# A change to a kernel

A Trainium2 kernel in Tile. Each change is traced through the code before it is run; then its result is given, and at the end why.

## The inputs

From the reference program:

~~~python
D_MODEL = 1024
BATCH = 1
SEQ = 1024
DEPTH = 2
CTX_LEN = 256
GRID_W = 64
N_MIXERS = 3
MIXER_POOL = 0
MIXER_ATTN = 1
MIXER_RET = 2
POOL_WINDOWS = (2, 4, 8, 16)
POOL_GROUP = D_MODEL // 4
ATTN_HEADS = 8
ATTN_KV_HEADS = 2
ATTN_HEAD_DIM = D_MODEL // ATTN_HEADS
ATTN_GROUP = ATTN_HEADS // ATTN_KV_HEADS
Q_BLOCK = 128
ROPE_THETA = 10000.0
RET_HEADS = 4
RET_DK = D_MODEL // RET_HEADS
RET_DV = 2 * D_MODEL // RET_HEADS
RET_CHUNK = 128
D_FF = 2816
CONV_WIDTH = 3
EPS = 1e-6
kernel_name = 'hybrid_pool_gqa_retention_convffn_dit'
_drawn_inputs = setup_inputs
def setup_inputs(seed: int = 0) -> dict:
    key = jax.random.key(seed)
    ks = jax.random.split(key, 22)
    n_pool, n_attn, n_ret = _layer_counts()
    d = D_MODEL
    def nrm(k, shape):
        return jax.random.normal(k, shape, jnp.float32)
    def w(k, shape, fan_in, gain=1.0):
        return nrm(k, shape) * (gain * fan_in ** -0.5)
    def ones_noise(k, shape):
        return 1.0 + 0.05 * nrm(k, shape)
    decay_base = jnp.asarray(np.log(2.0 ** (5 + np.arange(RET_HEADS)) - 1.0).astype(np.float32))
    return {
        'x': nrm(ks[0], (BATCH, SEQ, d)),
        'c': nrm(ks[1], (BATCH, d)),
        'ctx': nrm(ks[2], (BATCH, CTX_LEN, d)),
        'c_ctx': nrm(ks[3], (d,)),
        'ada_w': w(ks[4], (DEPTH, d, 6 * d), d, 0.5),
        'ada_b': 0.01 * nrm(ks[5], (DEPTH, 6 * d)),
        'norm_w': ones_noise(ks[6], (DEPTH, 2, d)),
        'pool_w': w(ks[7], (n_pool, 4, POOL_GROUP, POOL_GROUP), POOL_GROUP),
        'pool_b': 0.01 * nrm(ks[8], (n_pool, d)),
        'pool_scale': ones_noise(ks[9], (n_pool, d)),
        'attn_w_qkv': w(ks[10], (n_attn, d, (ATTN_HEADS + 2 * ATTN_KV_HEADS) * ATTN_HEAD_DIM), d),
        'attn_q_gain': ones_noise(ks[11], (n_attn, ATTN_HEAD_DIM)),
        'attn_k_gain': ones_noise(ks[12], (n_attn, ATTN_HEAD_DIM)),
        'attn_w_o': w(ks[13], (n_attn, ATTN_HEADS * ATTN_HEAD_DIM, d), ATTN_HEADS * ATTN_HEAD_DIM),
        'ret_w_in': w(ks[14], (n_ret, d, 2 * RET_HEADS * RET_DK + 2 * RET_HEADS * RET_DV), d),
        'ret_decay_logit': decay_base[None, None, :] + 0.1 * nrm(ks[15], (n_ret, 2, RET_HEADS)),
        'ret_gn_w': ones_noise(ks[16], (n_ret, RET_HEADS * RET_DV)),
        'ret_w_out': w(ks[17], (n_ret, RET_HEADS * RET_DV, d), RET_HEADS * RET_DV),
        'ffn_w_up': w(ks[18], (DEPTH, d, 2 * D_FF), d),
        'ffn_conv_w': w(ks[19], (DEPTH, CONV_WIDTH, 2 * D_FF), CONV_WIDTH),
        'ffn_conv_b': 0.01 * nrm(ks[20], (DEPTH, 2 * D_FF)),
        'ffn_w_down': w(ks[21], (DEPTH, D_FF, d), D_FF),
    }
def setup_inputs(seed=0):
    import zlib
    import numpy as np
    out = dict(_drawn_inputs(seed))
    spreads = {}
    factors = {'ctx': 8.0,
     'c_ctx': 3.441,
     'ada_b': 3.839,
     'pool_b': 8.0,
     'pool_scale': 3.914,
     'attn_q_gain': 8.0,
     'attn_k_gain': 8.0,
     'ffn_conv_b': 8.0}
    for name, (base, spread) in spreads.items():
        noise = np.random.default_rng([zlib.crc32(name.encode()), seed]).standard_normal(out[name].shape)
        drawn = base * np.exp(spread * noise) if base else spread * noise
        out[name] = __import__('jax').numpy.asarray(drawn.astype(out[name].dtype))
    for name, factor in factors.items():
        out[name] = (out[name] * factor).astype(out[name].dtype)
    return out
~~~

## The kernel

This version passes the check below. Parts that the changes do not touch are left out, as marked.

~~~python
from contextlib import ExitStack
import numpy as np
import concourse.bass as bass
import concourse.tile as tile
from concourse import mybir
from concourse.masks import make_identity
from concourse._compat import with_exitstack
F32 = mybir.dt.float32
F32R = mybir.dt.float32r
AF = mybir.ActivationFunctionType
ALU = mybir.AluOpType
AX = mybir.AxisListType
PSUM = bass.MemoryType.PSUM
DRAM = bass.MemoryType.DRAM
P = 128
D = 1024
KT = D // P
LAT = 1024
CTX = 256
TOK = LAT + CTX
NT = TOK // P
NLT = LAT // P
# ... lines 23 to 31 left out
SEGS = ((0, LAT), (LAT, CTX))
# ... lines 33 to 39 left out
def _rope_table():
    pos = np.arange(LAT)
# ... lines 42 to 47 left out
def _band_table():
# ... lines 49 to 51 left out
    for g, w in enumerate(WINDOWS):
# ... lines 53 to 64 left out
def backbone(ctx: ExitStack, tc: tile.TileContext, io, out: bass.AP):
# ... lines 66 to 70 left out
    x1_d = dram.tile([TOK, D], F32, name="x1_d")
    x2_d = dram.tile([LAT, D], F32, name="x2_d")
    g0_d = [dram.tile([P, TOK], F32, name=f"g0_d{j}") for j in range(NJ)]
    sg0_d = [dram.tile([2, P, LAT], F32, name=f"sg0_d{f}") for f in range(NJ // 2)]
    tw0_d = [dram.tile([2, P, D], F32, name=f"tw0_d{f}") for f in range(NJ // 2)]
    row_d = dram.tile([4, D], F32, name="row_d")
    nc.alloc_sbuf_tensor("arena", [P, HEAP * 256], F32)
    arena0 = nc.sbuf_base - HEAP * 1024
    cp = ctx.enter_context(tc.tile_pool(name="const", bufs=1))
    pp = ctx.enter_context(tc.tile_pool(name="psum", bufs=1, space=PSUM))
    ident = cp.tile([P, P], F32, name="ident")
    ones = cp.tile([P, 2, 32], F32, name="ones")
    c_t = cp.tile([P, KT, 32], F32, name="c_t")
# ... lines 84 to 86 left out
    mod = cp.tile([P, 2, 6, 2, KT], F32, name="mod")
    eps = cp.tile([P, 1], F32, name="eps")
    pick = cp.tile([P, 2, 4], F32R, name="pick")
    part = cp.tile([P, 6], F32, name="part")
# ... lines 91 to 94 left out
    psum = pp.tile([P, 8 * 512], F32, name="psum")
    def at(kb, *shape, r=False):
        n, o = int(np.prod(shape)), int(round(kb * 1024))
        key = o, n, r
        if key not in placed:
            placed[key] = nc.alloc_sbuf_tensor_at(
                f"a{o}_{n}{'r' if r else ''}", [P, n], F32R if r else F32, offset=arena0 + o).ap()
        v = placed[key]
# ... lines 103 to 107 left out
    class Ring:
        def __init__(self, items):
            self.items, self.n = list(items), 0
        def __call__(self):
            self.n += 1
            return self.items[(self.n - 1) % len(self.items)]
    def bank(b):
        return psum[:, b * 512 : (b + 1) * 512]
    tm_lat, tm_ctx = at(TM, NLT, D), at(TM + 4 * NLT, NT - NLT, D)
    def tm(i, *cut):
        v = tm_lat[:, i] if i < NLT else tm_ctx[:, i - NLT]
        return v[:, cut[0] : cut[1]] if cut else v
    def tm_pair(i):
        return tm_lat[:, i : i + 2] if i < NLT else tm_ctx
    make_identity(nc, ident)
    nc.vector.memset(eps, EPS)
# ... lines 124 to 126 left out
    nc.gpsimd.memset(c_t, 0.0)
    def split(hi, lo, src, lo_eng=None):
        nc.scalar.copy(hi, src)
        (lo_eng or nc.gpsimd).tensor_tensor(out=lo, in0=src, in1=hi.bitcast(F32), op=ALU.subtract)
    def mm3(ps, lh, ll, rh, rl, first, last, shared=False):
        nc.tensor.matmul(ps, lh, rh, start=first, stop=False, skip_group_check=shared)
        nc.tensor.matmul(ps, lh, rl, start=False, stop=False, skip_group_check=shared)
        nc.tensor.matmul(ps, ll, rh, start=False, stop=last, skip_group_check=shared)
    def rstd_a(ss, n_mean, r):
        nc.scalar.activation(r, ss, AF.Sqrt, scale=1.0 / n_mean, bias=eps)
    def rstd_b(ss, n_mean, m, r, t):
        nc.vector.tensor_scalar(out=m, in0=ss, scalar1=1.0 / n_mean, scalar2=EPS, op0=ALU.mult, op1=ALU.add)
        nc.vector.reciprocal(r, r)
        nc.vector.scalar_tensor_tensor(out=t, in0=m, scalar=-0.5, in1=r, op0=ALU.mult, op1=ALU.mult)
        nc.vector.tensor_tensor(out=t, in0=t, in1=r, op=ALU.mult)
        nc.vector.scalar_tensor_tensor(out=r, in0=t, scalar=1.5, in1=r, op0=ALU.add, op1=ALU.mult)
    def rstd_from(ss, n_mean, m, r, t):
        rstd_a(ss, n_mean, r)
        rstd_b(ss, n_mean, m, r, t)
    todo = []
    def on(t, *fns):
        for fn in fns:
            todo.append((t, len(todo), fn))
    raw = Ring(at(160 + 4 * q, D) for q in range(4))
    dts = [(at(10 * k, TOK, r=True), at(10 * k + 5, TOK, r=True)) for k in range(KT)]
    pwl = [(at(o, 4, 2, 256, r=True), at(o + 8, 4, 2, 256, r=True)) for o in (80, 120)]
    pwr = at(144, 4, 2, 256)
    bands = [at(112 + 2.125 * v, BAND) for v in range(3)]
    scaled = [at(112 + 2.125 * (3 + i), BAND) for i in range(NT)]
    edges = at(139.75, EDGE)
    rcc, r0 = (at(157 + 0.5 * q, P) for q in range(2))
    gateb, gates, poolb = (at(153 + q, 256) for q in range(3))
    r1, rc = at(152, P), [at(152.5 + 0.5 * q, P) for q in range(4)]
    arow0 = Ring(at(158 + q, 256) for q in range(2))
    mixrow = [at(96 + 4 * s, D) for s in range(2)]
    junk2 = at(144, D)
    xh2 = [at(o, D) for o in (112, 116, 124, 100, 96, 136, 140, 148, 104, 108)]
    ys = Ring(at(o, D) for o in (148, 136))
    one = Ring(bank(b) for b in range(7))
    idg = ident.rearrange("p (g r) -> p r g", g=4)
    for q in range(2):
        nc.vector.tensor_tensor(out=pick[:, q], in0=idg[:, q], in1=idg[:, 2 + q], op=ALU.add)
    nc.vector.tensor_reduce(out=part[:, 0:4], in_=idg[:, 0:4], axis=AX.X, op=ALU.add)
    nc.vector.tensor_tensor(out=part[:, 4:5], in0=part[:, 2:3], in1=part[:, 3:4], op=ALU.add)
    nc.vector.tensor_tensor(out=part[:, 5:6], in0=part[:, 0:1], in1=part[:, 1:2], op=ALU.add)
    nc.vector.tensor_tensor(out=part[:, 5:6], in0=part[:, 5:6], in1=part[:, 4:5], op=ALU.subtract)
    def row_parts(x, hi, y, to):
        nc.scalar.copy(hi, x)
        nc.vector.tensor_scalar(out=y, in0=hi.bitcast(F32), scalar1=part[:, 5:6], scalar2=None, op0=ALU.mult)
        nc.vector.scalar_tensor_tensor(out=to, in0=x, scalar=part[:, 4:5], in1=y, op0=ALU.mult, op1=ALU.add)
    def row_mm(ps, src, s, first, groups=range(4)):
        for g in groups:
            nc.tensor.matmul(ps[:, g * 256 : (g + 1) * 256], pick[:, s, g : g + 1].broadcast_to([P, P]), src,
                             start=first, stop=True)
    for i in range(NT):
        src = x_in[i * P : (i + 1) * P] if i < NLT else ctx_in[(i - NLT) * P : (i - NLT + 1) * P]
        nc.sync.dma_start(tm(i), src)
        if i == 2:
            nc.sync.dma_start(bands[0], io["band"][:, 0:BAND])
            nc.sync.dma_start(edges, io["band"][:, BAND : BAND + EDGE])
        if i == 0:
            nc.sync.dma_start(rcc[0:8], io["c"].rearrange("b (k p) -> (b k) p", p=P))
            nc.sync.dma_start(rcc[8:16], io["c_ctx"].rearrange("(k p) -> k p", p=P))
    def rows_load():
        nc.sync.dma_start(r0[0:48], ada_b_rows(io, 0))
        nc.sync.dma_start(r0[48:80], io["norm_w"].rearrange("l s (k p) -> (l s k) p", p=P))
    def group_load(n):
        dst, src, c = ((poolb, io["pool_b"], 0), (gateb, io["ada_b"], 2 * D), (gates, io["pool_scale"], 0))[n // 4]
        g = n % 4
        row = src[0:1, c + g * 256 : c + (g + 1) * 256]
        nc.sync.dma_start(dst[32 * g : 32 * g + 32], row.partition_broadcast(32).rearrange("p a b -> p (a b)"))
    def rows_load2():
        nc.sync.dma_start(r1[0:48], ada_b_rows(io, 1))
        for l in range(2):
            nc.sync.dma_start(rc[2 * l][0:88], io["ffn_conv_w"][l, 0:2].rearrange("t (k p) -> (t k) p", p=P))
            nc.sync.dma_start(rc[2 * l + 1][0:44], io["ffn_conv_w"][l, 2].rearrange("(k p) -> k p", p=P))
            nc.sync.dma_start(rc[2 * l + 1][44:88], io["ffn_conv_b"][l].rearrange("(k p) -> k p", p=P))
        nc.sync.dma_start(gain[:, 0], io["attn_q_gain"].partition_broadcast(P).rearrange("p a b -> p (a b)"))
        nc.sync.dma_start(gain[:, 1], io["attn_k_gain"].partition_broadcast(P).rearrange("p a b -> p (a b)"))
# ... lines 206 to 208 left out
    def queue(key, kb, fn):
        loads.append((tenant.get(kb), fn))
        tenant[kb] = key
    def pump(key=None):
        used.add(key)
        while loads and loads[0][0] in used:
            loads.pop(0)[1]()
    def queue_ada(n, kb):
        def fn():
            u, k = units0[n // KT], n % KT
            loaded[n] = at(kb, D)
            nc.sync.dma_start(loaded[n], ada_w[0, k * P : (k + 1) * P, u * D : (u + 1) * D])
        queue(n, kb, fn)
    def pw_in():
        for g in range(4):
            nc.sync.dma_start(pwr[:, g], io["pool_w"][0, g].rearrange("(k p) c -> p k c", p=P))
    adab = [cols[:, 16:64], cols[:, 112:160]]
    normw = cols[:, 64:96].rearrange("p (l s k) -> p l s k", l=2, s=2)
    def rows_in(src, a, b):
        pt, n = one(), b - a
        nc.tensor.transpose(pt[:, 0:n], src[0:n], ident[0:n, 0:n])
        nc.vector.tensor_copy(cols[:, a:b], pt[:, 0:n])
    def silu_c():
        for q in range(4):
            nc.scalar.activation(c_t[:, :, q], cols[:, 8 * (q % 2) : 8 * (q % 2) + 8], AF.Silu)
    def rows_in2():
# ... lines 235 to 238 left out
        nc.scalar.copy(cols[:, 112:160], pt[:, 0:48])
        for l in range(2):
            nc.scalar.copy(conv[l], pt[:, 64 + 176 * l : 240 + 176 * l].rearrange("p (t k) -> p t k", t=4))
    def to_row(src, n, r, ps, stg):
        nc.tensor.transpose(ps[0 : n * KT, 0:P], src, ident)
# ... lines 244 to 247 left out
    def ada_mm(n):
        wt, k, ps = loaded.pop(n), n % KT, bank(7)[:, 0:256]
        for j in range(4):
            nc.tensor.matmul(
                ps[32 * j : 32 * j + 32], c_t[:, k, :], wt[:, j * 256 : (j + 1) * 256],
                start=k == 0, stop=k == KT - 1, tile_position=(0, 32 * j))
        pump(n)
# ... lines 255 to 258 left out
    def ada_row(row=None, on_act=False):
        row = arow0() if row is None else row
        if on_act:
            nc.scalar.copy(row, bank(7)[:, 0:256])
# ... lines 263 to 266 left out
    def ada_turn(u, pt):
        ptv = turned_rows(arows.pop(), pt)
        bias = adab[0][:, u * 8 : u * 8 + 8].rearrange("p (j b) -> p b j", b=2)
        for s in range(2):
            nc.vector.tensor_tensor(
                out=mod[:, 0, u, s].rearrange("p (j b) -> p b j", b=2), in0=ptv[:, :, :, s], in1=bias, op=ALU.add)
    def scale_cols(l, sub, streams):
        for s in range(streams):
            m = mod[:, l, 3 * sub + 1, s]
            nc.vector.scalar_tensor_tensor(
                out=m, in0=m, scalar=1.0, in1=normw[:, l, sub], op0=ALU.add, op1=ALU.mult)
    ss, mm_, rs, tt_ = (st[:, q, 0:NT] for q in range(4))
    def square(i, out_, on_act):
        if on_act:
            nc.scalar.activation(out_, tm(i), AF.Square, accum_out=ss[:, i : i + 1])
        else:
            nc.vector.scalar_tensor_tensor(
                out=out_, in0=tm(i), scalar=1.0, in1=tm(i), op0=ALU.mult, op1=ALU.mult, accum_out=ss[:, i : i + 1])
    def rstd_of(a, b):
        rstd_from(ss[:, a:b], D, mm_[:, a:b], rs[:, a:b], tt_[:, a:b])
    def make_bands():
        o = 0
        for v in (1, 2):
            eng = nc.vector if v == 1 else nc.gpsimd
            eng.tensor_copy(bands[v], bands[0])
            for g, w in enumerate(WINDOWS):
                n = w // 2 if v == 1 else w // 2 - 1
                q = BOFF[g] + (w // 2 - 1 if v == 1 else P)
                if n:
                    eng.tensor_copy(bands[v][:, q : q + n], edges[:, o : o + n])
                o += n
    def scale_band(i):
        v = 1 if i in (0, NLT) else 2 if i in (NLT - 1, NT - 1) else 0
        nc.vector.tensor_scalar(out=scaled[i], in0=bands[v], scalar1=rs[:, i : i + 1], scalar2=1.0,
                                op0=ALU.mult, op1=ALU.mult)
    def window(kt, o, n):
        g = kt // 2
        w = WINDOWS[g]
        so, sn = next((a, m) for a, m in SEGS if a <= o < a + m)
        tiles = list(range(o // P, (o + n) // P))
        tiles += [i for i in (tiles[0] - 1, tiles[-1] + 1) if so <= i * P < so + sn]
        parts = []
        for i in tiles:
            first = i * P - w // 2 + 1
# ... lines 311 to 354 stand in the diff
        for s in range(2):
            sh = mod[:, 0, 0, s]
            for g, w in enumerate(WINDOWS):
                k2 = slice(2 * g, 2 * g + 2)
                nc.vector.tensor_scalar(out=zs[:, k2, s], in0=sh[:, k2], scalar1=float(w), scalar2=1.0 / w,
                                        op0=ALU.mult, op1=ALU.mult)
            nc.vector.tensor_tensor(out=zs[:, :, s], in0=zs[:, :, s], in1=sh, op=ALU.subtract)
        nc.vector.tensor_copy(zs[:, :, 2:4], zs[:, :, 0:2])
    def shift_b(ps):
        for b in range(2):
            for g in range(4):
                nc.tensor.matmul(ps[32 * g : 32 * g + 32, 0:256], zs[:, 2 * g + b], pwr[:, g, b],
                                 start=b == 0, stop=b == 1, tile_position=(0, 32 * g))
        nc.vector.tensor_tensor(out=row_x, in0=ps[:, 0:256], in1=poolb, op=ALU.add)
        row_parts(row_x, row_hi, row_y, bias_t)
    def square2(i):
        square(i, junk2, True)
    def keep(i):
        nc.sync.dma_start(x1_d[i * P : (i + 1) * P], tm(i))
    def norm2(i, on_act=False):
        if on_act:
            nc.scalar.activation(xh2[i], tm(i), AF.Copy, scale=rs[:, i : i + 1])
# ... lines 377 to 383 stand in the diff
    for n in range(5 * KT):
        queue_ada(n, slots[n])
        if n == 1:
            loads.append((None, rows_load))
        if n == 7:
# ... lines 389 to 438 stand in the diff
    hfr = Ring(at(120 + q, CTX) for q in range(4))
    def h2_at(o, k):
        return tuple(h[k // (KT // 2)][:, k % (KT // 2)] if o == 512 else h[:, k] for h in h2[o])
    T3 = 0.648
    def hl(kb, *shape):
        n = int(np.prod(shape)) / 256
        return at(kb, *shape, r=True), at(kb + n, *shape, r=True)
    def play(pe, acts):
        acts = sorted(acts, key=lambda a: a[0])
        t = n = 0
        for dur, fn in pe:
            while n < len(acts) and acts[n][0] <= t + 1e-6:
                acts[n][1]()
                n += 1
            fn()
            t += dur
        for _, fn in acts[n:]:
            fn()
    def span(pe):
        return sum(d for d, _ in pe)
    NH2, HC = NJ // 2, 512
    def tt2(o, x, y, op):
        return lambda: nc.vector.tensor_tensor(out=o, in0=x, in1=y, op=op)
    def sums_load(src, dst):
        nc.sync.dma_start(dst.rearrange("p a b -> p (a b)"), src)
    def kept(dst, wa, wb):
        return [lambda q=q, w=w: nc.sync.dma_start(dst[q], w.rearrange("p a b -> p (a b)")) for q, w in enumerate((wa, wb))]
    def units_sums(dst, wa, wb, swap=False):
        (a11, a21), (a12, a22) = ((w[:, swap], w[:, 1 - swap]) for w in (wa, wb))
        return [tt2(a22, a21, a22, ALU.add), tt2(a21, a11, a21, ALU.subtract), tt2(a11, a22, a11, ALU.subtract),
                tt2(a12, a12, a11, ALU.subtract)], kept(dst, wa, wb)
    def weights_sums(dst, wa, wb):
        b11, b12, b21, b22 = wa[:, 0], wa[:, 1], wb[:, 0], wb[:, 1]
        return [tt2(b11, b12, b11, ALU.subtract), tt2(b12, b22, b12, ALU.subtract), tt2(b22, b22, b11, ALU.subtract),
                tt2(b21, b21, b22, ALU.subtract)], kept(dst, wa, wb)
    def side_sums(w_dn, g_d, tw_d, sg_d, swap):
        r = [([w_dn[f], w_dn[f + NH2]], lambda wa, wb, f=f: weights_sums(tw_d[f], wa, wb)) for f in range(NH2)]
        u = [([g_d[f][:, 0:LAT], g_d[f + NH2][:, 0:LAT]], lambda wa, wb, f=f: units_sums(sg_d[f], wa, wb, swap)) for f in range(NH2)]
        return r[:-1] + u + r[-1:]
    HK = KT // 2
    last = NJ - 1
    co = LAT
# ... lines 481 to 487 left out
    slots = [(at(o, HK, P, r=True), at(o + 2, HK, P, r=True)) for o in (152, 156, 80, 84, 88, 92, 120, 124, 208, 212)]
# ... lines 489 to 491 left out
    place = {(j, op): slots[((0, 1, 8, 9), (2, 3, 4, 5))[j][n]] for j in range(2) for n, op in enumerate(PLAIN)}
    place.update({(j, op): slots[(8 * (j - 2) + n) % 10] for j in range(2, NJ) for n, op in enumerate(OPS)})
    sfa, sfb = at(128, HK, P), at(130, HK, P)
    s1c0, vsum0, rsum0 = [at(52, 512), at(132, 512)], at(48, 512), at(50, 512)
    cs0, csc = (at(32, LAT), at(36, LAT)), (at(134, CTX), at(135, CTX))
    cs_early = at(112, LAT), at(116, LAT)
    wr0 = {}
    def w0_load(j):
        for part in range(2):
            wr0[j, part] = at(raw_kb[2 * (j % 2) + part], KT, P)
            c = part * DFF + j * P
            nc.sync.dma_start(wr0[j, part], w_up0[:, :, c : c + P])
    def w0_make(j, op):
# ... lines 505 to 508 left out
        src = {"a11": a11, "a12": a12, "a21": a21, "a22": a22, "s1": sfa, "s2": sfb, "s3": sfa, "s4": sfb}[op]
        if op == "s2":
            tt(sfa, a21, a22, ALU.add)
            tt(sfb, sfa, a11, ALU.subtract)
        elif op == "s3":
            tt(sfa, a11, a21, ALU.subtract)
        elif op == "s4":
            tt(sfb, a12, sfb, ALU.subtract)
        split(*place[j, op], src)
# ... lines 518 to 521 left out
    def ctx_ps(j, value):
        if j > 1:
            return bank(7)[:, CTX * value : CTX * value + CTX]
        return bank(((6, 2), (4, 5))[j][value])[:, 0:CTX]
    def step0(j, p):
        wh, wl = place[j, STEP[p]]
        if isinstance(p, int):
            (xhi, xlo), ps, first, n = x0[p], bank(banks0(j)[p]), p in (1, 6, 3, 7), 512
        else:
            q = int(p[1] == "b")
            (xhi, xlo), n, first = half_of(co, q), CTX, not q
            ps = ctx_ps(j, p[0] == "V")
        last_ = isinstance(p, int) or not first
        def mm(k):
            mm3(ps, wh[:, k], wl[:, k], xhi[:, k], xlo[:, k], first and not k, last_ and k == HK - 1, True)
        return [(T3 * n / 512, lambda k=k: mm(k)) for k in range(HK)]
    def plain0(j, half, o):
        ps = bank(((0, 4), (2, 6))[j][half] + o // 512)
        def mm(k):
            wh, wl = place[j, PLAIN[2 * half + k // HK]]
            mm3(ps, wh[:, k % HK], wl[:, k % HK], *h2_at(o, k), not k, k == KT - 1)
        return [(T3, lambda k=k: mm(k)) for k in range(KT)]
    def plus(out_, ps, other):
        nc.vector.tensor_tensor(out=out_, in0=ps, in1=other, op=ALU.add)
    def conv_ops(l, j, half, dst, src, n):
        cv, f = conv[l], half * NJ + j
        def ident():
            nc.scalar.activation(dst, src, AF.Identity, scale=cv[:, 1, f : f + 1], bias=cv[:, 3, f : f + 1])
        def tap(t):
            d = t - 1
            lo, hi = max(0, -d), min(n, n - d)
            nc.vector.scalar_tensor_tensor(out=dst[:, lo:hi], in0=src[:, lo + d : hi + d], scalar=cv[:, t, f : f + 1],
                                           in1=dst[:, lo:hi], op0=ALU.mult, op1=ALU.add)
        r = [ident, lambda: tap(0), lambda: tap(2)]
        return r if half else r + [lambda: nc.scalar.activation(dst, dst, AF.Silu)]
    def timed(t, gaps, fns):
        return [(t + g, fn) for g, fn in zip(gaps, fns)]
    def gated(j, c0, c1, a):
        n = c0.shape[1]
        nc.vector.tensor_tensor(out=c1, in0=c0, in1=c1, op=ALU.mult)
        nc.sync.dma_start(g0_d[j][:, a : a + n], c1)
    def ctx_acts(j, tg, tv, silu=1.5):
        r = timed(tg, (0.1, 0.6, 1.0, silu), conv_ops(0, j, 0, csc[0], ctx_ps(j, 0), CTX))
        r += timed(tv, (0.1, 0.6, 1.0), conv_ops(0, j, 1, csc[1], ctx_ps(j, 1), CTX))
        return r + [(max(tv + 1.6, tg + silu + 0.1), lambda: gated(j, *csc, LAT))]
    def lat_acts(j, t12, t21, tg, silu=3.8, value=0.9):
        g, v = 1024 * (j % 2), (6 if j == 1 else 4) * 512
        cs = cs0 if j else cs_early
        r = timed(t12, (0.8, 1.8, 2.8, silu), conv_ops(0, j, 0, cs[0], psum[:, g : g + LAT], LAT))
        r += timed(t21, (value, value + 1, value + 2), conv_ops(0, j, 1, cs[1], psum[:, v : v + LAT], LAT))
        return r + [(tg, lambda: gated(j, *cs, 0))]
    def up0_acts(j, end):
# ... lines 574 to 577 left out
        value = max(end.get((j + 1, 1), 0) - t21, 0.9)
        tg = max(t21 + value + 3.2, end.get((j + 1, 6), 0) + 0.1)
        sums = [
            (end[j, 1] - 0.06, lambda: nc.scalar.copy(s1c0[j % 2], b0)),
            (end[j, 6], lambda: plus(vsum0, bx, s1c0[j % 2])),
            (end[j, 5], lambda: plus(rsum0, bx, s1c0[j % 2])),
            (end[j, 7], lambda: plus(b3, b2, rsum0)),
            (t12, lambda: plus(b1, b1, rsum0)),
            (t21, lambda: plus(b2, b2, vsum0)),
        ]
        return sums + lat_acts(j, t12, t21, tg, value=value) + ctx_acts(j, end[j, "Gb"], end[j, "Vb"])
    def queue_up(j):
        for p in range(2):
            def fn(p=p):
                wr0[j, p] = at(raw_kb[2 * (j % 2) + p], KT, P)
                c = p * DFF + j * P
                nc.sync.dma_start(wr0[j, p], w_up0[:, :, c : c + P])
            queue((j, p), raw_kb[2 * (j % 2) + p], fn)
    queue_up(0)
    for n in range(5 * KT, 6 * KT):
        queue_ada(n, raw_kb[(n + 2) % 4])
    queue_up(1)
    queue_up(2)
    pump()
    def made(j, ops, free=()):
        for op in ops:
            w0_make(j, op)
        for p in free:
# ... lines 606 to 613 stand in the diff
        for q in range(n // P):
            nc.tensor.transpose(pt[:, q * P : (q + 1) * P], xh2[a + q][:, kt * P : (kt + 1) * P], ident)
        s = 0 if o < LAT else 1
        sc, sh = mod[:, 0, 4, s, kt : kt + 1], mod[:, 0, 3, s, kt : kt + 1]
        hi, lo = h2_at(o, kt)
        f = feat0[o][kt // HK][:, kt % HK] if o < LAT else hfr()
        if kt % 2 and o == 0:
            nc.scalar.activation(f, pt[:, 0:n], AF.Identity, scale=sc, bias=sh)
        else:
            nc.vector.tensor_scalar(out=f, in0=pt[:, 0:n], scalar1=sc, scalar2=sh, op0=ALU.mult, op1=ALU.add)
        if o == LAT and kt < 3:
            nc.vector.tensor_scalar(out=hi, in0=pt[:, 0:n], scalar1=sc, scalar2=sh, op0=ALU.mult, op1=ALU.add)
        else:
            nc.scalar.activation(hi, pt[:, 0:n], AF.Identity, scale=sc, bias=sh)
        eng = nc.vector if kt % 2 else nc.gpsimd
        eng.tensor_tensor(out=lo, in0=f, in1=hi.bitcast(F32), op=ALU.subtract)
    def ada_last(k):
        ada_mm(5 * KT + k)
        if k == KT - 1:
            ada_row(at(144, 256))
    def t0_subs(q):
        b11, b21, b12, b22 = (h[:, q] for o in (0, 512) for h in feat0[o])
        for o, x, y in ((b11, b12, b11), (b12, b22, b12), (b22, b22, b11), (b21, b21, b22)):
            nc.vector.tensor_tensor(out=o, in0=x, in1=y, op=ALU.subtract)
    def t0_hi(m):
        nc.scalar.copy(t_sp[m][0], t_f32[m])
    def t0_lo(m):
        nc.vector.tensor_tensor(out=t_sp[m][1], in0=t_f32[m], in1=t_sp[m][0].bitcast(F32), op=ALU.subtract)
    t3 = Ring(bank(b) for b in (1, 3, 5))
    turns = [(0.22, lambda kt=kt: turn_h2(co, kt, t3())) for kt in range(KT)]
    turns += [(0.44, lambda kt=kt, o=o: turn_h2(o, kt, t3())) for o in (0, 512) for kt in range(KT)]
    ada5 = [(0.5, lambda k=k: ada_last(k)) for k in range(KT)]
    ada5_rows = [(0.2, lambda: ada_turn(5, bank(7)[:, 256:512])), (0.1, lambda: to_row(mod[:, 0, 5], 2, 0, bank(7), at(145, P)))]
    pe, end, use = turns[:3], {}, {}
    rest = turns[3:]
    def put(items, j=None, p=None, every=0, also=()):
        also = list(also)
        t0 = span(pe)
        for n, item in enumerate(items):
            pe.append(item)
            if every and rest and n % every == every - 1:
                pe.append(rest.pop(0))
            if also:
                pe.append(also.pop(0))
        t1 = span(pe) + 0.05
        if p is not None:
            end[j, p] = t1
            if j:
                op = STEP[p]
                use[j, op] = min(t0, use.get((j, op), (t0,))[0]), t1
# ... lines 664 to 671 left out
    assert not rest
# ... lines 673 to 686 left out
    acts = [(1, lambda: rstd_of(4, NLT))] + [(2, lambda i=i: norm2(i, i > 5)) for i in range(4, NLT)]
    acts += [(t_man, lambda: ctx.enter_context(tc.manual_schedule()))]
    acts += [(t_lat + 0.01 * q, lambda q=q: t0_subs(q)) for q in range(HK)]
    acts += [(t_lat + 2 + n, lambda m=m: t0_hi(m)) for n, m in enumerate((1, 0, 2, 3))]
    acts += [(t_lat + 6 + n, lambda m=m: t0_lo(m)) for n, m in enumerate((1, 0, 2, 3))]
    for j, t in ((0, end0), (1, end1)):
        acts += ctx_acts(j, end[j, "Gb"], end[j, "Vb"], max(1.5, j * (end[2, 1] - end[j, "Gb"]))) + lat_acts(j, t - 0.7 + 1.3 * j, t - 0.7, t + 4 + 6 * j, 3.8 + 4.5 * j)
    acts += [(t_raw + 0.1 * n, lambda op=op: w0_make(1, op)) for n, op in enumerate(PLAIN)]
    t_made = 0
    for j in range(2, NJ):
        if j < last:
            acts.append((max(t_made, use[j, "a11"][0] - 9) + 0.01, lambda j=j: w0_load(j + 1)))
        for n, op in enumerate(OPS):
# ... lines 700 to 708 left out
    sums0.insert(NH2 - 1, sums0.pop())
    def sums0_acts(n, t_load, t_make, gap, t_keep, wab=sum0):
        rows_, make = sums0[n]
        fns, stores = make(*wab)
        r = [(t_load + 0.01 * q, lambda r=r, w=w: sums_load(r, w)) for q, (r, w) in enumerate(zip(rows_, wab))]
        return r + [(t_make + gap * m, fn) for m, fn in enumerate(fns)] + [(t_keep + 0.1 * q, fn) for q, fn in enumerate(stores)]
    for j in range(2, NJ):
        acts += sums0_acts(j - 2, end.get((j - 1, 7), end1 + 2) + 0.1, end[j, 6] + 0.15, 0.01, end[j, 6] + 7)
    PRODUCTS = (1, 6, 2, 7, 5, 4, 3)
# ... lines 718 to 720 left out
    def units_at(g_d, sg_d, first):
        h = [slice(o, o + HC) for o in (first, HC - first)]
        k = [slice(HC * (q ^ (first > 0)), HC * (q ^ (first > 0)) + HC) for q in range(2)]
# ... lines 724 to 726 left out
    def weights_at(w_dn, tw_d):
        a, b = slice(0, HC), slice(HC, D)
# ... lines 729 to 732 left out
    wdc = Ring((at(a, D, r=True), at(b, D, r=True)) for a, b in ((152, 156), (80, 84), (88, 92), (120, 124)))
    gdc_raw = Ring(at(108 + q, CTX) for q in range(4))
    gdc = Ring(hl(136 + 2 * q, CTX) for q in range(4))
    wgd0 = Ring((hl(a, HC), hl(b, HC)) for a, b in ((64, 68), (112, 116), (88, 92), (120, 124), (80, 84)))
    x0_in, t0_out = Ring(at(o, HC) for o in (76, 78, 128, 130)), Ring(at(o, HC) for o in (142, 144))
    g2rows = [at(72, D), at(56, D)]
    d0_raw, d0 = {}, {}
    def d0_load(n, parts=(0, 1)):
        if n < len(seq0):
            p, f = seq0[n]
            ctx_ = p == "ctx"
            if 0 in parts:
                r = raw()
                d0_raw[n] = [r, None] if ctx_ else [r[:, 0:HC], r[:, HC:D]]
                nc.sync.dma_start(d0_raw[n][0], w_dn0[f] if ctx_ else W0_AT[p](f))
            if 1 in parts:
                if ctx_:
                    d0_raw[n][1] = gdc_raw()
                nc.sync.dma_start(d0_raw[n][1], g0_d[f][:, LAT:TOK] if ctx_ else G0_AT[p](f))
    def d0_split(n):
        if n < len(seq0):
            w, u = d0_raw.pop(n)
            ws, gs = (wdc(), gdc()) if seq0[n][0] == "ctx" else wgd0()
            split(*gs, u, nc.vector)
            split(*ws, w, nc.vector if seq0[n][0] == "ctx" and n > 3 else None)
# ... lines 758 to 761 left out
    def d0_item(n, a):
        p, f = seq0[n]
        def mm():
            (wh, wl), (gh, gl) = d0[n]
            if p == "ctx":
                t, c = a // 2 * P, a % 2 * HC
                mm3(bank(BX[a]), gh[:, t : t + P], gl[:, t : t + P], wh[:, c : c + HC], wl[:, c : c + HC], f == 0, f == last, True)
            else:
                mm3(bank(BANKS0[p][a]), gh[:, a * P : (a + 1) * P], gl[:, a * P : (a + 1) * P], wh, wl,
# ... lines 771 to 776 left out
    def cut0(i, half):
        return tm(i, half * HC, (half + 1) * HC), g2rows[int(i >= NLT)][:, half * HC : (half + 1) * HC]
    def d0_out(i, half, b, add=False):
        v, g2 = cut0(i, half)
        if add:
            nc.vector.tensor_tensor(out=v, in0=bank(b), in1=v, op=ALU.add)
        nc.vector.tensor_tensor(out=v, in0=v if add else bank(b), in1=g2, op=ALU.mult)
        nc.gpsimd.tensor_tensor(out=v, in0=v, in1=xin0[i, half], op=ALU.add)
    def u20_out(i):
        v, g2 = cut0(i, 1)
        nc.vector.tensor_tensor(out=v, in0=v, in1=g2, op=ALU.mult)
# ... lines 788 to 824 left out
    def ada_cols(u, row, pt, streams):
        ptv = turned_rows(row, pt)
        bias = adab[1][:, u * 8 : u * 8 + 8].rearrange("p (j b) -> p b j", b=2)
# ... lines 828 to 862 left out
    def wq_split(cg, q, eng=None):
        hi, lo = (w[:, 2 * q : 2 * q + 2] for w in wq[cg])
# ... lines 865 to 868 left out
        nc.scalar.activation(xh, tm(i), AF.Square, accum_out=st[:, 0, i : i + 1])
# ... lines 870 to 872 left out
        nc.scalar.activation(xh, tm(i), AF.Copy, scale=st[:, 2, i : i + 1])
    def turn_half(i, l, sub, hf, xh, f, pt, on_act=False):
# ... lines 875 to 877 left out
        for q in range(4):
            kt = 4 * hf + q
# ... lines 880 to 886 left out
    def turn_tile(i, l, sub, xh, f, hi, lo, banks, on_act=False):
# ... lines 888 to 900 left out
    def prep_b(i, hf, pt, on_act=False):
# ... lines 902 to 904 left out
    def prep_items(i, banks, on_act=False):
# ... lines 906 to 911 left out
        ps = []
# ... lines 913 to 923 left out
    def shape_qk(i, which, part):
# ... lines 925 to 938 left out
        eng = nc.gpsimd if which == "q" else nc.vector
# ... lines 940 to 945 left out
    def rope_ops(i, which):
# ... lines 947 to 952 left out
        eng = nc.gpsimd if which == "q" else nc.vector
# ... lines 954 to 1017 left out
    for a in range(4):
        lo, hi, d = a, 4 + a, 2.6 * a + 0.05
# ... lines 1020 to 1107 left out
        nc.scalar.activation(pb, pb, AF.Exp, scale=-1.0, bias=s_[:, 0:1], accum_out=s_[:, 1:2])
# ... lines 1109 to 1133 left out
    def v_split(k, eng=None):
# ... lines 1135 to 1167 left out
    NTOT = NU * NT
# ... lines 1169 to 1176 left out
    slots = [n for n in range(NT, NTOT) if n % NT in (4, 8)]
# ... lines 1178 to 1183 left out
        for fn in ada_reduce(u) if k == KT - 1 else ():
# ... lines 1185 to 1218 left out
        for fn in extra.get(n, ()):
# ... lines 1220 to 1230 left out
        ps = mmb()
# ... lines 1232 to 1238 left out
    def turn3(i):
# ... lines 1240 to 1242 left out
        hi, lo = (h[:, :, (i % 4) * P : (i % 4 + 1) * P] for h in h3[i // 4 * 512])
# ... lines 1244 to 1249 left out
    HK = KT // 2
# ... lines 1251 to 1270 left out
        for part in range(2):
# ... lines 1272 to 1291 left out
        (hi, lo), src = (gate_of(j), wraw[j, 0]) if which == 5 else (
            sums_of(j)[which], sf_of(j)[which] if which < 4 else wraw[j, 1][:, HK:])
# ... lines 1294 to 1303 left out
    def product(j, p):
# ... lines 1305 to 1308 left out
        ps, first = bank(banks_of(j)[p]), p in (1, 6, 3, 7)
# ... lines 1310 to 1314 left out
        ps = bank((0, 4)[half] + o // 512)
# ... lines 1316 to 1319 left out
    def up_acts(j, end):
# ... lines 1321 to 1323 left out
        def ident(half):
            f = half * NJ + j
            src = psum[:, b[1] * 512 : (b[1] + 2) * 512] if half == 0 else psum[:, 4 * 512 : 6 * 512]
            nc.scalar.activation(cs1[half], src, AF.Identity, scale=cv[:, 1, f : f + 1], bias=cv[:, 3, f : f + 1])
        def tap(half, t):
# ... lines 1329 to 1331 left out
            lo, hi = max(0, -d), min(LAT, LAT - d)
# ... lines 1333 to 1371 left out
        eng.tensor_tensor(out=tsp[m][1], in0=tfs[m], in1=tsp[m][0].bitcast(F32), op=ALU.subtract)
# ... lines 1373 to 1394 left out
    for fn in w_sums(1)[2:]:
# ... lines 1396 to 1422 left out
    for j in range(2, NJ):
# ... lines 1424 to 1431 left out
        else:
            hi, lo = ([lambda j=j, w=w, h=h: split_parts(j, w)[h]() for w in range(6)] for h in range(2))
# ... lines 1434 to 1459 left out
    seq = [(p, f) for p in PRODUCTS for f in range(NH2)]
# ... lines 1461 to 1493 left out
        ps, o, g2 = bank(BANKS[{(0, 0): 2, (1, 1): 5, (1, 0): 4}[row, half]][a]), stage(), g2r[:, half * HC : (half + 1) * HC]
# ... lines 1495 to 1552 left out
def kernel(**inputs):
# ... lines 1554 to 1560 left out
    for name, a in given.items():
        arrays[f"in_{name}_dram"] = a
        io[name] = nc.dram_tensor(f"in_{name}_dram", a.shape, mybir.dt.from_np(a.dtype), kind="ExternalInput").ap()
# ... lines 1564 to 1568 left out
~~~

## The check

Each version is built for the chip and then run in the instruction-level simulator with its race detector on. The run must end, and the outputs must be finite and agree with the reference within bounds. A version can fail by a data race, a semaphore race, a deadlock, NaN or inf, wrong values, a read of memory that it has not written, or a refusal by the build. The simulator fills memory that was never written with NaN and refuses most reads of bytes that still belong to an earlier tile. Tile gives a tile its slot at its first write; tiles of one tag take their slots in the order in which the code first writes them, while other ready work may be reordered; a deadlock over slots is found when the kernel is built.

## Change 1, to the kernel above

~~~diff
--- before.py
+++ after.py
@@ -311,44 +311,54 @@
             a, b = max(first, o), min(i * P + P + w // 2, o + n)
             if a < b:
                 parts.append((i, a, b, BOFF[g] - first))
-        ps = one()
+        ps = wps[kt, o] = one()
         for q, (i, a, b, sh) in enumerate(parts):
             nc.tensor.matmul(ps[:, a - o : b - o], tm(i, kt * P, (kt + 1) * P), scaled[i][:, a + sh : b + sh],
                              start=q == 0, stop=q == len(parts) - 1, skip_group_check=True)
+    wps = {}
+    def window_hi(kt, o, n):
+        nc.scalar.copy(dts[kt][0][:, o : o + n], wps[kt, o][:, 0:n])
+    def window_lo(kt, o, n):
         hi, lo = (d[:, o : o + n] for d in dts[kt])
-        split(hi, lo, ps[:, 0:n], nc.vector)
-    def fold_scale(s, kt):
+        nc.vector.tensor_tensor(out=lo, in0=wps.pop((kt, o))[:, 0:n], in1=hi.bitcast(F32), op=ALU.subtract)
+    def fold_hi(s, kt):
+        g, b = divmod(kt, 2)
+        nc.scalar.activation(pwl[s][0][:, g, b], pwr[:, g, b], AF.Copy, scale=mod[:, 0, 1, s, kt : kt + 1])
+    def fold_lo(s, kt):
         g, b = divmod(kt, 2)
         hi, lo, a = pwl[s][0][:, g, b], pwl[s][1][:, g, b], mod[:, 0, 1, s, kt : kt + 1]
-        nc.scalar.activation(hi, pwr[:, g, b], AF.Copy, scale=a)
         nc.vector.scalar_tensor_tensor(out=lo, in0=pwr[:, g, b], scalar=a, in1=hi.bitcast(F32),
                                        op0=ALU.mult, op1=ALU.subtract)
-    pairs = Ring(psum[:, q * D : (q + 1) * D] for q in range(2))
+    pairs = Ring(psum[:, q * D : (q + 1) * D] for q in range(3))
     gate_t, bias_t = at(156, 256, r=True), at(143, 256, r=True)
     row_x, row_hi, row_y = at(140, 256), at(141, 256, r=True), at(142, 256)
     def gate_rows():
-        x = row_x
-        nc.vector.tensor_tensor(out=x, in0=bank(7)[:, 0:256], in1=gateb, op=ALU.add)
-        nc.vector.tensor_tensor(out=x, in0=x, in1=gates, op=ALU.mult)
-        row_parts(x, row_hi, row_y, gate_t)
-    def gate_in(s):
-        row_mm(psum[:, 4 * 512 : 6 * 512], gate_t, s, True)
-        for c, b in ((0, 4), (512, 5)):
-            nc.scalar.copy(mixrow[s][:, c : c + 512], bank(b))
-    def mix(i):
+        nc.vector.tensor_tensor(out=row_x, in0=bank(7)[:, 0:256], in1=gateb, op=ALU.add)
+        nc.vector.tensor_tensor(out=row_x, in0=row_x, in1=gates, op=ALU.mult)
+        row_parts(row_x, row_hi, row_y, gate_t)
+    def gate_mm(s, h):
+        for g in range(2):
+            nc.tensor.matmul(bank(6)[:, g * 256 : (g + 1) * 256],
+                             pick[:, s, 2 * h + g : 2 * h + g + 1].broadcast_to([P, P]), gate_t, start=True, stop=True)
+    def gate_in(s, h):
+        nc.scalar.copy(mixrow[s][:, h * 512 : (h + 1) * 512], bank(6))
+    def mix(i, part):
         s = int(i >= NLT)
-        ps = pairs()
-        for g in range(4):
+        if not part:
+            mixps[i] = pairs()
+        ps = mixps[i]
+        if part == 2:
+            row_mm(ps, bias_t, s, False)
+            return
+        for g in (2 * part, 2 * part + 1):
             for b in range(2):
                 hi, lo = (d[:, i * P : (i + 1) * P] for d in dts[2 * g + b])
-                mm3(ps[:, g * 256 : (g + 1) * 256], hi, lo, pwl[s][0][:, g, b], pwl[s][1][:, g, b], b == 0, False)
-            row_mm(ps, bias_t, s, False, (g,))
-        mixps[i] = ps
+                mm3(ps[:, g * 256 : (g + 1) * 256], hi, lo, pwl[s][0][:, g, b], pwl[s][1][:, g, b], b == 0, False, True)
     mixps = {}
-    def mix_out(i, eng):
+    def mix_out(i):
         y = ys()
         nc.vector.tensor_tensor(out=y, in0=mixps.pop(i), in1=mixrow[int(i >= NLT)], op=ALU.mult)
-        eng.tensor_tensor(out=tm(i), in0=tm(i), in1=y, op=ALU.add)
+        nc.vector.tensor_tensor(out=tm(i), in0=tm(i), in1=y, op=ALU.add)
     zs = at(152, KT, 32)
     def shift_a():
         nc.gpsimd.memset(zs, 0.0)
@@ -377,7 +387,7 @@
         else:
             nc.vector.tensor_scalar(out=xh2[i], in0=tm(i), scalar1=rs[:, i : i + 1], scalar2=None, op0=ALU.mult)
     def arrive(n):
-        return 15.3 + 1.33 * n + 2.7 * (n >= KT)
+        return 20.2 + 1.29 * n + 2.6 * (n >= KT)
     raw_kb = (160, 164, 168, 172)
     tenant.update({kb: "windows" for kb in (112, 116)})
     slots = 3 * (raw_kb + (96, 100, 104, 108)) + raw_kb + (104, 108, 112, 116) + 2 * raw_kb
@@ -389,50 +399,83 @@
             loads.append((None, pw_in))
         if 8 <= n < 20:
             loads.append((None, lambda n=n: group_load(n - 8)))
-    on(3.4, lambda: rows_in(rcc, 0, 16), silu_c, lambda: nc.scalar.activation(tt_[:, 0:1], c_t[:, 0, 0:1], AF.Sqrt, scale=0.0, bias=eps))
-    on(7, make_bands)
-    on(21, lambda: rows_in(r0, 16, 96))
+    on(3.4, lambda: rows_in(rcc, 0, 16))
+    on(5.6, silu_c, lambda: nc.scalar.activation(tt_[:, 0:1], c_t[:, 0, 0:1], AF.Sqrt, scale=0.0, bias=eps))
+    on(9.2, make_bands)
     junk = Ring(at(64 + 4 * q, D) for q in range(4))
-    for i in range(NT):
-        on(4 + 1.46 * i + 0.8 * (i > 2), lambda i=i: square(i, junk(), i % 2 == 0))
-    on(10.6, lambda: rstd_of(0, 4))
-    on(11.9, lambda: rstd_of(4, 5))
-    on(20.5, lambda: rstd_of(5, NT))
-    for i in range(NT):
-        on(11.2 if i < 4 else 12.6 if i == 4 else 22.5, lambda i=i: scale_band(i))
-    for kt in range(KT):
-        on(12.8 + 1.4 * kt, lambda kt=kt: window(kt, 0, 512))
-        on(24.5 + 1.7 * kt, lambda kt=kt: window(kt, 512, 512))
-        on(38 + 1.2 * kt, lambda kt=kt: window(kt, LAT, CTX))
-    on(47.7, lambda: pump("windows"))
-    for n in range(5 * KT):
-        on(arrive(n), lambda n=n: ada_mm(n))
+    for i, (t, on_act) in enumerate(((3.3, 1), (7.1, 0), (9, 1), (10.6, 0), (12.1, 1), (14, 1), (15.2, 1), (16.4, 0), (17, 1), (19.2, 0))):
+        on(t, lambda i=i, on_act=on_act: square(i, junk(), on_act))
+    def rstd_at(ta, tb, a, b):
+        cut = [v[:, a:b] for v in (ss, mm_, rs, tt_)]
+        on(ta, lambda: rstd_a(cut[0], D, cut[2]))
+        on(tb, lambda: rstd_b(cut[0], D, *cut[1:]))
+    rstd_at(11.9, 12, 0, 4)
+    rstd_at(13.3, 14.9, 4, 5)
+    rstd_at(17.7, 18, 5, NLT)
+    rstd_at(20.4, 20.7, NLT, NT)
+    for i, t in enumerate((13.1, 13.5, 14, 14.4, 15.8, 18.9, 19, 19.1, 21.6, 21.7)):
+        on(t, lambda i=i: scale_band(i))
+    on(24, lambda: rows_in(r0, 16, 96))
+    MIXED = (0, 1, 8, 9, 2, 3, 4, 5, 6, 7)
+    seq = [("w", kt, o, n) for o, n in ((0, 512), (512, 512), (LAT, CTX)) for kt in range(KT)]
+    seq += [("m", i, part) for i in MIXED for part in range(3)]
+    t = n = 0
+    ended = {}
+    t = 14
+    for e in seq:
+        while n < 5 * KT and arrive(n) <= t:
+            on(t, lambda n=n: ada_mm(n))
+            t, n = t + 0.57, n + 1
+            ended[n - 1] = t
+        if e[0] == "w":
+            on(t, lambda e=e: window(*e[1:]))
+            t += 1.75 if t < 17 else 0.97 * e[3] / 512
+            on(t, lambda e=e: window_hi(*e[1:]))
+            on(t + 0.6, lambda e=e: window_lo(*e[1:]))
+            if e[1:3] == (KT - 1, LAT):
+                on(t, lambda: pump("windows"))
+                wend = t
+        else:
+            if e[2] == 2 and e[1] == MIXED[0]:
+                t = max(t, ended[2 * KT - 1] + 5.8)
+            on(t, lambda e=e: mix(*e[1:]))
+            t += (1.43, 1.43, 0.48)[e[2]]
+            ended["mix", e[1]] = t
+    assert n == 5 * KT
     for q, u in enumerate(units0[:5]):
-        t = arrive(KT * q + 7) + 0.1
+        t = ended[KT * q + 7] + 0.1
         if u == 2:
             on(t, gate_rows)
-            on(t + 1.3, *(lambda s=s: gate_in(s) for s in range(2)))
+            for m in range(4):
+                on(t + 1.7 + 0.85 * m, lambda m=m: gate_mm(*divmod(m, 2)))
+                on(t + 2 + 0.85 * m, lambda m=m: gate_in(*divmod(m, 2)))
+            gated_at = t + 3.7
+            on(t + 6, rows_load2)
             continue
         on(t, lambda q=q: ada_row(on_act=q > 2))
-        on(t + 1.3, lambda u=u, q=q: ada_turn(u, bank(6)))
-    on(arrive(7) + 1.5, lambda: scale_cols(0, 0, 2))
-    for s in range(2):
-        for kt in range(KT):
-            on((29.5, 48)[s] + 0.4 * kt, lambda s=s, kt=kt: fold_scale(s, kt))
-    t = arrive(15) + 1.9
+        on(t + 0.4, lambda u=u, q=q: ada_turn(u, bank(6)))
+    t = ended[7] + 1.3
+    on(t, lambda: scale_cols(0, 0, 2))
+    for m in range(2 * KT):
+        s, kt = divmod(m, KT)
+        t_ = (max(t, arrive(KT) - 1.2) if not s else wend + 1) + 0.45 * kt
+        on(t_, lambda s=s, kt=kt: fold_hi(s, kt))
+        on(t_ + 0.4, lambda s=s, kt=kt: fold_lo(s, kt))
+    t = ended[15] + 1.3
     on(t, shift_a)
-    on(t + 2.5, lambda: shift_b(bank(6)))
-    on(arrive(23) + 8, rows_load2)
-    on(72, rows_in2)
-    on(arrive(31) + 1.5, lambda: scale_cols(0, 1, 2))
-    for n, i in enumerate((0, 1, 8, 9, 2, 3, 4, 5, 6, 7)):
-        t = 48.5 + (5.6 * n if n < 4 else 21.5 + 3.4 * (n - 4))
-        on(t, lambda i=i: mix(i))
-        on(t + 5, lambda i=i: mix_out(i, nc.gpsimd))
-        on(t + 7, lambda i=i: square2(i), lambda i=i: keep(i))
-    on(75.5, lambda: rstd_of(8, 10), lambda: norm2(8, True), lambda: norm2(9, True))
-    for q in range(2):
-        on(80 + 4 * q, lambda q=q: rstd_of(2 * q, 2 * q + 2), *(lambda i=i: norm2(i, True) for i in (2 * q, 2 * q + 1)))
+    on(t + 2.3, lambda: shift_b(bank(6)))
+    on(75, rows_in2)
+    on(ended[31] + 1.3, lambda: scale_cols(0, 1, 2))
+    for n, i in enumerate(MIXED):
+        t = max(ended["mix", i] + 0.1, gated_at + 2.5 * n)
+        on(t, lambda i=i: mix_out(i))
+        on(t + 2.5, lambda i=i: square2(i))
+        on(t + 3, lambda i=i: keep(i))
+        if i in (9, 1, 3):
+            a = i - 1
+            t += 7 * (i == 1)
+            rstd_at(t + 3.9, t + 4.2, a, i + 1)
+            on(t + 5.2, lambda a=a: norm2(a, True), lambda a=a: norm2(a + 1, True))
     h2 = {0: (at(0, KT, 512, r=True), at(16, KT, 512, r=True)),
           512: tuple([at(o + 8 * q, KT // 2, 512, r=True) for q in range(2)] for o in (32, 48)),
           LAT: (at(64, KT, CTX, r=True), at(72, KT, CTX, r=True))}
@@ -606,8 +649,9 @@
             pump((j, p))
     on(83, lambda: made(0, ("a11", "a12"), (0,)))
     on(84, lambda: made(0, ("a21", "a22"), (1,)))
-    for _, _, fn in sorted(todo, key=lambda e: e[:2]):
-        fn()
+    with tc.manual_schedule():
+        for _, _, fn in sorted(todo, key=lambda e: e[:2]):
+            fn()
     def turn_h2(o, kt, pt):
         n = 512 if o < LAT else CTX
         a = o // P
~~~

### Trace

**Step 1. The diff, hunk by hunk.**
- `window`: PSUM stays in `wps[kt, o] = one()`. `split` becomes `window_hi` (Act) and `window_lo` (Vector) on `dts`.
- `fold_scale` becomes `fold_hi` (Act) and `fold_lo` (Vector) on `pwl`, reading `pwr` and `mod`.
- `pairs`: three pairs, banks 0 to 5, instead of two.
- `gate_rows` is reworded. `gate_in` becomes `gate_mm` and `gate_in`, one half at a time through bank 6.
- `mix` is cut into parts 0, 1 and 2 with `shared=True`. `mix_out` is all Vector.
- `arrive` has new constants.
- The `on(...)` list has new times for `square`, `rstd_a`/`rstd_b`, `scale_band`, windows, `ada_mm`, folds, gates, mixes and norms.
- The drain of `todo` is wrapped in `tc.manual_schedule()`.

**Step 2. What the order of `todo` means.** The loop runs `sorted(todo, key=lambda e: e[:2])`, so each closure issues its instructions by its time, ties going to the earlier `on`. Tile takes its RAW, WAR and WAW edges from the access history as instructions are issued. A read issued before its only write therefore gets no RAW edge; the later write waits on the read instead. Each producer must sort before its consumer, whatever `manual_schedule` does.

**Step 3. Squares and rstd.** Squares 0 to 3 are at 3.3, 7.1, 9 and 10.6, and `rstd_at(11.9, 12, 0, 4)` follows. Square 4 at 12.1 precedes 13.3. Squares 5, 6 and 7 at 14, 15.2 and 16.4 precede 17.7. Squares 8 and 9 at 17 and 19.2 precede 20.4. In `rstd_at`, `cut` is (ss, m, r, t): `rstd_a` gets `cut[2]` as r, and `*cut[1:]` gives m, r, t in the right order. No consumer comes early here.

**Step 4. Bands against rstd.** `make_bands` is at 9.2. `scale_band` times are, for i = 0 to 9: 13.1, 13.5, 14, 14.4, 15.8, 18.9, 19, 19.1, 21.6, 21.7. Tiles 0 to 3 need 12, tile 4 needs 14.9, tiles 5 to 7 need 18, and tiles 8 and 9 need 20.7. All hold.

**Step 5. Windows against bands, first trip.** `t = 14` is set just before `for e in seq`. The first entry is ("w", 0, 0, 512). `arrive(0)` is 20.2, so the inner while does not run, and `on(t, lambda e=e: window(*e[1:]))` lands at 14.0.

Inside, `tiles = list(range(0, 4))`, so 0, 1, 2 and 3. For i = 3, `first` = 384 - w//2 + 1, which with the first window of 2 gives 384. Then a = max(384, 0) = 384, b = min(384 + 128 + 1, 512) = 512. Since a < b, the part is appended and the matmul reads `scaled[3][:, a + sh : b + sh]`.

Is `scaled[3]` written by then? Its printed writer is `scale_band(3)`, which sorts at 14.4. `scale_band(2)` at 14 was registered earlier than the window, so it wins its tie; 14.4 does not. The window's four matmuls are issued before `scale_band(3)`.

**Step 6. Could an earlier write fill those bytes?** `scaled[3]` is at 112 + 2.125 × 6 = 124.75 KiB, to 126.875. `bands` end at 118.375. `pwl[1]` at 120 to 136 covers it, but `fold_hi(1, ...)` comes after `wend`. `xh2` at 124 is written in `norm2`, later still. The ada loads pumped at the start use 160 to 172 and 96 to 108, plus 112 and 116 later. The row loads are above 152. Input tiles go to `TM`, whose constant is left out, but they are separate data in use by the same matmul. So nothing printed writes 124.75 before the first window, and the read finds never-written bytes.

In the old schedule, bands 0 to 3 sorted at 11.2 and window 0 at 12.8, so the order existed; the new times remove it.

**Step 7. Later windows.** kt = 1 sorts at 15.75, after 14.4; with w = 2 tile 4 gives first = 512, a = b, no part. kt = 2 at 17.5 has w = 4, first = 511, and needs `scaled[4]` at 15.8: present. The second block needs tiles 3 to 7, ready by 19.1, and starts well past 20. The context block needs 8 and 9 by 21.7, also met. Only the first window is early.

**Step 8. Junk over `dts`.** `junk` occupies 64 to 80, over `dts[6]` and `dts[7]`. The last square is at 19.2. kt = 4 ends at 20.41 and kt = 6 is later, so its `window_hi` follows every junk write. This closes on times.

**Step 9. Mix, folds and PSUM.** `ended[15]` is about 43, so `shift_b` is at about 46.5 and mix part 2 of tile 0 at 48.6 or later: `bias_t` is written first. The s = 0 folds start no earlier than 31.92 and finish before the mixes; the s = 1 folds start after `wend`, with two mixes ahead of tile 8. Three pairs cover banks 0 to 5. The fourth mix reuses tile 0's pair around 61, while `mix_out(0)` sorts at `gated_at`, near 57.

Do the two groups in one bank clear each other? `start` falls at b == 0 for each 256-column group, after the earlier group's mm3 calls. The Trainium skill states that a first matmul clears the bits of the whole 2 KiB bank but not the data. The first group's later part 2 matmul has start False and would then meet clear bits in columns 0 to 255 unless something set them again. Any repair of that is absent: `row_mm(ps, bias_t, s, False)` now runs after all groups, where the old code issued it per group.

**Step 10. That point, followed.** For bank 0, g = 0 accumulates and sets its columns; g = 1 with start clears them and sets columns 256 to 511. Part 2 with g = 0 then overwrites columns 0 to 255 with the bias alone. The old code finished g = 0, bias included, before g = 1. This is a second fault, met much later.

**Step 11. Gates.** `gate_in` for s = 0 sorts at t + 2 and t + 2.85, before `mix_out(0)` at t + 3.7; for s = 1 the last is t + 4.55, before tile 8's at t + 8.7 or later. Bank 6 is written and copied alternately in issue order.

**Step 12. Weighing.** The first fault met is the first window's read of `scaled[3]`, certain from the sort keys 14 and 14.4: bytes never written, NaN under the simulator. The lost partial sums in `mix` come afterwards. So the forecast is a read of unwritten memory, with NaN as the nearest other name for it.

Verdict before the run: it reads memory that it has not written, or goes out of bounds (chance of passing: 4 in 100).

### Result

The version read memory that it had not written, or went out of bounds.

~~~text
RuntimeError: Attempt to read data for sbuf tensor a127744_538_167 (id: 54) accessed memory that's uninitialized
~~~

## Trying a fix

Step 5 found it: offset 127744 is 124.75 KiB, `scaled[3]`, read at 14 and written at 14.4. Writing it at 14 wins the tie. Step 10's cleared bits need one start per bank. Likewise `ada_mm(32)`, at `ended[31]`, precedes the `ada_row` of the unit before it, 0.1 later.

~~~diff
--- before.py
+++ after.py
@@ -354,5 +354,5 @@
             for b in range(2):
                 hi, lo = (d[:, i * P : (i + 1) * P] for d in dts[2 * g + b])
-                mm3(ps[:, g * 256 : (g + 1) * 256], hi, lo, pwl[s][0][:, g, b], pwl[s][1][:, g, b], b == 0, False, True)
+                mm3(ps[:, g * 256 : (g + 1) * 256], hi, lo, pwl[s][0][:, g, b], pwl[s][1][:, g, b], not (g % 2 or b), False, True)
     mixps = {}
     def mix_out(i):
@@ -414,5 +414,5 @@
     rstd_at(17.7, 18, 5, NLT)
     rstd_at(20.4, 20.7, NLT, NT)
-    for i, t in enumerate((13.1, 13.5, 14, 14.4, 15.8, 18.9, 19, 19.1, 21.6, 21.7)):
+    for i, t in enumerate((13.1, 13.5, 14, 14, 15.8, 18.9, 19, 19.1, 21.6, 21.7)):
         on(t, lambda i=i: scale_band(i))
     on(24, lambda: rows_in(r0, 16, 96))
@@ -444,5 +444,5 @@
     assert n == 5 * KT
     for q, u in enumerate(units0[:5]):
-        t = ended[KT * q + 7] + 0.1
+        t = ended[KT * q + 7] - 0.1
         if u == 2:
             on(t, gate_rows)
~~~

All four bands of the first window are now written first. One start per bank leaves the other columns' bits clear, so they overwrite, and the bias then adds. At `ended` minus 0.1, `ada_row` falls between the last `ada_mm` of its unit, 0.57 before `ended`, and the next. Left open: whether `row_mm`, which lacks `skip_group_check`, is accepted after the shared products, and what the left-out lines use. Chance of passing: 68 in 100.

The patched version stopped with an error in the simulator.

~~~text
RuntimeError: I-710: start=False matmul into psum_124 outside an open accumulation group in that PSUM bank (none started, already stopped, or the data belongs to another group): missing start=True?
~~~

### A second try, on top of the first

The run shows the `scaled[3]` read gone, while the first patch fell short in `mix`. I-710 names a `start=False` matmul into PSUM with no open group in that bank; likely it is the bias in `row_mm`, issued by part 2. Change 1 gave the `mm3` calls `skip_group_check`, opened two column groups in each bank and left both biases to the end, where each `row_mm` also stops the bank's group at its first column group. One start per bank cannot mend that. A repair must close each column group with its own bias before the next starts, as the code before the change did, with the check on for all of them. The bias must then precede part 0, so the wait on `ended[2 * KT - 1] + 5.8` moves there; the halves, three pairs and interleaving stay.

~~~diff
--- before.py
+++ after.py
@@ -348,11 +348,9 @@
             mixps[i] = pairs()
         ps = mixps[i]
-        if part == 2:
-            row_mm(ps, bias_t, s, False)
-            return
         for g in (2 * part, 2 * part + 1):
             for b in range(2):
                 hi, lo = (d[:, i * P : (i + 1) * P] for d in dts[2 * g + b])
-                mm3(ps[:, g * 256 : (g + 1) * 256], hi, lo, pwl[s][0][:, g, b], pwl[s][1][:, g, b], not (g % 2 or b), False, True)
+                mm3(ps[:, g * 256 : (g + 1) * 256], hi, lo, pwl[s][0][:, g, b], pwl[s][1][:, g, b], b == 0, False)
+            row_mm(ps, bias_t, s, False, (g,))
     mixps = {}
     def mix_out(i):
@@ -419,5 +417,5 @@
     MIXED = (0, 1, 8, 9, 2, 3, 4, 5, 6, 7)
     seq = [("w", kt, o, n) for o, n in ((0, 512), (512, 512), (LAT, CTX)) for kt in range(KT)]
-    seq += [("m", i, part) for i in MIXED for part in range(3)]
+    seq += [("m", i, part) for i in MIXED for part in range(2)]
     t = n = 0
     ended = {}
@@ -437,8 +435,8 @@
                 wend = t
         else:
-            if e[2] == 2 and e[1] == MIXED[0]:
+            if e[2] == 0 and e[1] == MIXED[0]:
                 t = max(t, ended[2 * KT - 1] + 5.8)
             on(t, lambda e=e: mix(*e[1:]))
-            t += (1.43, 1.43, 0.48)[e[2]]
+            t += 1.67
             ended["mix", e[1]] = t
     assert n == 5 * KT
~~~

Each 256-column group now runs start, products, bias and stop before the next one starts, the sequence that passed before. `shift_b` sorts near 46.7 and the first `mix` at 48.9, so `bias_t` is written first. Recounted, `mix_out(0)` near 58.2 still precedes the fourth mix, near 70.3, on its pair, and every `ada_row` still precedes the next unit. The left-out bank of `rows_in2` at 75 and the manual order remain risks. Chance of passing: 76 in 100.

The patched version passed the check.

The pass confirms the three mends together; it was not run on a chip. No run tested the `ada_row` hunk alone. The patch cures the unwritten read and, by the rule on written-bits, the cleared bits of step 10, and it gives up part of the change: the first `mix` no longer starts before `bias_t`. "One start per bank cannot mend that" and "A repair must close each column group" are false for the sums: one start leaves the written-bits right, and only the group check refused it. The forecast guessed at the left-out bank of `rows_in2`.

## Why change 1 failed

`todo` is issued in order of time, and a tie goes to the earlier `on`. Dependencies follow issue order, so a producer has to sort before its first reader. The rule comes from the code and the first message. Before the change, bands 0 to 3 were at 11.2 and window 0 at 12.8. A chip would be harmed too: by the code the matmul takes whatever SBUF holds, and the later write only waits on that read (not run on a chip).

The second fault has its own rule. A `start` clears the written-bits of the whole bank in the quadrants that its matmul writes, here all four, as the Trainium skill's page on PSUM states. By the second message the simulator's check, where it is on, also wants each `start=False` matmul inside a group that is open in its bank. The kernel before the change met both, since `mix` issued `row_mm(ps, bias_t, s, False, (g,))` before the next group's `start`, with no `skip_group_check` on the products.

The trace in hindsight. The forecast was right. Step 5 decided it, with 14.4 against 14.0, and step 6 placed the tile at 124.75 KiB. Both hold.

The first result settles only the first window's read. The second fault of steps 9 and 10 was not run as traced: the first try had changed the `start` flags, and the run then stopped on the group check, before any values were compared. The reasoning on cleared bits agrees with the Trainium skill on PSUM, and the patched version avoids the fault by giving each column group its bias before the next `start`. Step 6 left `TM` open; it named the unseen constant. The 43, 57 and 61 in step 9 are estimates; recounted they are 43.1, 57.2 and 62.7, and the order that step 9 draws from them holds. The trace did not compare each `ada_row` with the next unit's `ada_mm` and so missed a third fault: by the printed times `ada_mm(32)`, whose `start` overwrites bank 7, sorts at about 64.65 and the `ada_row` that reads the bank at about 64.75. That rests on a recount, and no run showed it.

To carry over. When a change reorders hand-timed closures, compare the sort key of every producer with that of the first consumer, tile by tile including the last one it reads, here `scale_band(3)` against the first `window`. Where it also splits an accumulation, recheck each bank's `start` and `stop` in the new order.
